# A change to a kernel

A Trainium2 kernel in raw Bass. Each change is traced through the code before it is run; then its result is given, and at the end why.

## The inputs

From the reference program:

~~~python
D_MODEL = 1024
BATCH = 1
SEQ = 256
DEPTH = 2
N_MIXERS = 2
N_A = (DEPTH + 1) // 2
N_B = DEPTH // 2
LRU_WIDTH = D_MODEL
N_LRU_BLOCKS = 4
LRU_BLOCK = LRU_WIDTH // N_LRU_BLOCKS
CONV_WIDTH = 4
LRU_C = 8.0
A_MIN = 0.9
A_MAX = 0.999
HEAD_DIM = 64
N_HEADS = D_MODEL // HEAD_DIM
Q_BLOCK = 128
D_FF = int(math.ceil(8 * D_MODEL / 3 / 256)) * 256
RMS_EPS = 1e-6
DEPTH_2 = 1
MOBA_HEADS = 8
MOBA_HEAD_DIM = 64
MOBA_BLOCK = 256
MOBA_TOPK = 3
MOBA_Q_CHUNK = 64
DIFF_HEADS = 4
DIFF_HEAD_DIM = 64
ATTN_Q_BLOCK = 128
ROPE_THETA = 10000.0
N_GROUPS = 4
EXPERTS_PER_GROUP = 8
N_EXPERTS = N_GROUPS * EXPERTS_PER_GROUP
EXPERT_TOPK = 2
D_EXPERT = 512
NORM_EPS = 1e-6
NEG_INF = -1e30
MOBA_WIDTH = MOBA_HEADS * MOBA_HEAD_DIM
DIFF_QK_WIDTH = DIFF_HEADS * 2 * DIFF_HEAD_DIM
DIFF_V_WIDTH = DIFF_HEADS * 2 * DIFF_HEAD_DIM
_SEGMENTS = (MOBA_WIDTH, MOBA_WIDTH, MOBA_WIDTH, DIFF_QK_WIDTH, DIFF_QK_WIDTH, DIFF_V_WIDTH, D_MODEL, D_MODEL)
IN_WIDTH = sum(_SEGMENTS)
def setup_inputs(seed=0):
    out = dict(first_inputs(seed))
    for name, value in second_inputs(seed + 1).items():
        if name != "x":
            out[name + "_2"] = value
    return out
def setup_inputs(seed=0):
    import zlib
    import numpy as np
    out = dict(_drawn_inputs(seed))
    spreads = {}
    factors = {'lru_gate_b': 8.0,
     'b_ada_2': 3.224,
     'norm1_g_2': 8.0,
     'lambda_q1_2': 8.0,
     'lambda_k1_2': 8.0,
     'lambda_k2_2': 8.0,
     'diff_subln_g_2': 8.0,
     'norm2_g_2': 5.242,
     'b_group_2': 7.684,
     'b_expert_2': 8.0,
     'final_g_2': 2.949}
    for name, (base, spread) in spreads.items():
        noise = np.random.default_rng([zlib.crc32(name.encode()), seed]).standard_normal(out[name].shape)
        drawn = base * np.exp(spread * noise) if base else spread * noise
        out[name] = jnp.asarray(drawn.astype(out[name].dtype))
    for name, factor in factors.items():
        out[name] = (out[name] * factor).astype(out[name].dtype)
    return out
~~~

## The kernel

This version passes the check below. Parts that the changes do not touch are left out, as marked.

~~~python
from contextlib import ExitStack
import numpy as np
import concourse.bass as bass
from concourse import mybir
F32 = mybir.dt.float32
F32R = mybir.dt.float32r
BF16 = mybir.dt.bfloat16
I32 = mybir.dt.int32
ALU = mybir.AluOpType
ACT = mybir.ActivationFunctionType
AX_X = mybir.AxisListType.X
P = 128
SEQ = 256
D = 1024
KC = D // P
TC = SEQ // P
# ... lines 17 to 20 left out
HD = 64
N_EXP, N_GRP, GRP = 32, 4, 8
D_EXP = 512
EC = D_EXP // P
SLOTS = 2 * SEQ
# ... lines 26 to 31 stand in the diff
LAM_INIT = 0.2
HALF = KC // 2
C_ID, C_AFTER, C_BEFORE, C_ONES, C_ROT, C_STICK, C_NEG = 0, 128, 256, 384, 512, 640, 1024
C_IOTA = 1408
C_ROW = C_IOTA + GRP
N_CONST = C_ROW + 1
# ... lines 38 to 43 left out
RING = [n for n in UNITS if not n.startswith("ffn")]
PLACES = 3
UNIT = 4096
FFN_UNIT = 6144
MATRIX = 4096
EXPERT = 3 * MATRIX
EXPERT_SLOTS = 3
# ... lines 51 to 68 left out
SPLIT = ["km", "vm", "qd", "kd", "vd", "gm0", "gm1", "gd0", "gd1", "pm", "pd", "out0", "out1"]
# ... lines 70 to 74 left out
ADA_GROUP = 4
ADA_EARLY = 10
def program(nc, a, mod_dram, out):
    with ExitStack() as ctx:
        def sb(name, shape, dt=F32):
            return ctx.enter_context(nc.sbuf_tensor(name, shape, dt))
        def sem(name):
            return ctx.enter_context(nc.semaphore(name))
        with (nc.sbuf_tensor("parts", [P, EXPERT], F32R) as parts, nc.sbuf_tensor("parts_f", [P, EXPERT], F32R) as parts_f,
              nc.sbuf_tensor("parts_0", [P, UNIT], F32R) as parts_0, nc.sbuf_tensor("parts_1", [P, UNIT], F32R) as parts_1,
              nc.sbuf_tensor("parts_2", [P, UNIT], F32R) as parts_2):
            pass
        wbuf = sb("wbuf", [P, EXPERT_SLOTS * EXPERT])
        ring_f = wbuf[:, 3 * MATRIX:6 * MATRIX]
        ring_a = wbuf[:, 6 * MATRIX:9 * MATRIX]
        xT = sb("xT", [P, KC, SEQ])
        with nc.sbuf_tensor("big_parts", [P, 2048 + 9728], F32R) as big_parts:
            pass
# ... lines 93 to 98 stand in the diff
            pass
        rstd = sb("rstd", [P, SEQ])
        ada = sb("ada", [P, 48])
        gain = sb("gain", [P, 2, KC])
        small = sb("small", [P, 400])
        bias36 = sb("bias36", [P, N_GRP + N_EXP])
        info = sb("info", [1, 3 * N_EXP], I32)
        turned_mod = cols[:, R_CW:R_CW + 2 * KC]
        both_parts = small[:, 324:324 + N_ROUTE]
        before_half, ones_half, mask_half = count_half[:, 0:P], count_half[:, P:2 * P], count_half[:, 2 * P:2 * P + 2 * N_EXP]
        ps = ctx.enter_context(nc.psum_tensor("ps", [P, 8, 512], F32))
        ident = cst[:, C_ID:C_ID + P]
        after = cst[:, C_AFTER:C_AFTER + P]
        before = cst[:, C_BEFORE:C_BEFORE + P]
        ones = cst[:, C_ONES:C_ONES + P]
# ... lines 114 to 119 left out
        def flat(lo, n):
            return big[:, lo:lo + n]
        def fm(lo, k=KC):
# ... lines 123 to 149 left out
        rope = flat(TMP, 512)
        rope_t = flat(TMP + 512, 512)
        rope_u = flat(TMP + 1024, 512)
        ada_place = [wbuf[:, at:at + UNIT].rearrange("p (j f) -> p j f", j=ADA_GROUP) for at in (2 * MATRIX, 3 * MATRIX + FFN_UNIT)]
        c_row = wbuf[:, 6 * MATRIX - D:6 * MATRIX]
# ... lines 155 to 182 stand in the diff
        HI_AT = (FFN_UNIT, 0)
        X_AT = (MATRIX, FFN_UNIT + MATRIX)
        x_part = [parts_f[:, at:at + KC * SEQ].rearrange("p (k t) -> p k t", k=KC) for at in X_AT]
        merged_part = x_part
        qm_part = [region.rearrange("p (k t) -> p k t", k=4) for region in (big_parts[:, WORK:WORK + 1024], parts[:, 2 * MATRIX:2 * MATRIX + 1024])]
        qd_part = [parts[:, at:at + 1024].rearrange("p (k t) -> p k t", k=4) for at in (2 * MATRIX + 1024, 2 * MATRIX + 2048)]
# ... lines 189 to 224 left out
            sem(n) for n in ("osq_done", "osum_done", "oroot_done", "on_ready"))
        gate_done, gate_ev = sem("gate_done"), sem("gate_ev")
        merged_ready = sem("merged_ready")
        mod_stored, mod_turned, route_sum, route_shift = (sem(n) for n in ("mod_stored", "mod_turned", "route_sum", "route_shift"))
        part_done, part_ev, row_sq, half_ms, row_rstd, logit_read, zero_ready, h2_hi, h2_lo = (
# ... lines 230 to 237 stand in the diff
        def steps(name):
            return [sem(f"{name}_first"), sem(f"{name}_more")]
        xw_ready, gu_done, silu_done, hid_done, hidT_pe, hidT_ev, down_done, y_ev, comb_ready = (
            steps(n) for n in ("xw_ready", "gu_done", "silu_done", "hid_done", "hidT_pe", "hidT_ev", "down_done", "y_ev", "comb_ready"))
        more_done = sem("more_done")
        w_hi, w_lo, in_hi, in_lo = (sem(n) for n in ("w_hi", "w_lo", "in_hi", "in_lo"))
        rows_end, rows_kept, gate_in, final_in = (sem(n) for n in ("rows_end", "rows_kept", "gate_in", "final_in"))
# ... lines 245 to 247 left out
        def unit_view(name):
            at = RING.index(name) % PLACES * UNIT
# ... lines 250 to 255 left out
        def unit_parts(name):
            k = 4 if name[0] in "po" else KC
            hi, lo = HI_AT[SPLIT.index(name) % 2], (parts_0, parts_1, parts_2)[RING.index(name) % PLACES]
# ... lines 259 to 319 left out
        gu_place = [wbuf[:, s * EXPERT:s * EXPERT + 2 * MATRIX].rearrange("p (m k f) -> p m k f", m=2, k=KC) for s in range(EXPERT_SLOTS)]
        d_place = [kf(wbuf[:, s * EXPERT + 2 * MATRIX:(s + 1) * EXPERT], EC) for s in range(EXPERT_SLOTS)]
        def window(start, w):
            at = nc.s_assert_within(start + w * WIN, 0, SLOTS, skip_runtime_bounds_check_because="w * WIN is less than the expert's slots, which end by SLOTS, or w is 0")
            return bass.ds(at, WIN)
# ... lines 325 to 329 left out
        def load_gate_up(eng, s, e):
            for m, w in enumerate(("w_gate_2", "w_up_2")):
                eng.dma_start(gu_place[s][:, m], a[w][0, bass.ds(e, 1)].rearrange("e (p k) f -> p (e k) f", k=KC)).then_inc(gu_loaded[s], 16)
        def load_down(eng, s, e):
            eng.dma_start(d_place[s], a["w_down_2"][0, bass.ds(e, 1)].rearrange("e p k f -> p (e k) f")).then_inc(d_loaded[s], 16)
        block = ctx.enter_context(nc.Block())
        @block.sync
        def _(sp):
# ... lines 338 to 373 left out
            sp.dma_start(cst[:, 0:C_ONES], a["constants"][:, 0:C_ONES]).then_inc(const_in, 16)
            sp.dma_start(cst[:, C_ROT:], a["constants"][:, C_ROT:]).then_inc(const_in, 16)
            sp.dma_start(bias36[:], a["rows"][:, 0:N_GRP + N_EXP].to_broadcast([P, N_GRP + N_EXP])).then_inc(lam_in, 16)
            sp.dma_start(small[:, 0:4 * HD], a["rows"][:, N_GRP + N_EXP:].to_broadcast([P, 4 * HD])).then_inc(lam_in, 16)
# ... lines 378 to 390 left out
            load_gate_up(sp, 0, 0)
            sp.wait_ge(h_ready, 4 * KC)
            sp.dma_start(rope, a["rope"]).then_inc(rope_in, 16)
            for name in RING[RING.index("qd"):]:
# ... lines 395 to 404 stand in the diff
                sp.wait_ge(down_done[0], e + 1)
                load_down(sp, s, e + EXPERT_SLOTS)
            sp.wait_ge(mod_stored, 48)
            sp.wait_ge(spread_pe, 2)
            for h in range(2):
                sp.dma_start(gate_tile[h * WIN:(h + 1) * WIN], mod_dram[2:3, h * 512:(h + 1) * 512].to_broadcast([WIN, 512])).then_inc(gate_in, 16)
            sp.wait_ge(info_ready, 1)
# ... lines 412 to 416 left out
            sp.wait_ge(gu_done[0], e + 1)
            for j in range(LAST_PARTS):
                ks = slice(j * KC // LAST_PARTS, (j + 1) * KC // LAST_PARTS)
                for m, w in enumerate(("w_gate_2", "w_up_2")):
                    sp.dma_start(gu_place[s][:, m, ks], a[w][0, e].rearrange("(p k) f -> p k f", k=KC)[:, ks]).then_inc(last_loaded[j], 16)
            sp.wait_ge(down_done[0], e + 1 - EXPERT_SLOTS)
            load_down(sp, s, e)
            sp.wait_ge(gu_done[0], N_EXP + 1)
            sp.dma_start(final_row.rearrange("p h f -> p (h f)"), a["final_row"].to_broadcast([P, D])).then_inc(final_in, 16)
# ... lines 426 to 429 left out
            sp.wait_ge(stored, 16 * 2 * TC)
        @block.gpsimd
        def _(pool):
            wait_used(pool, f"ffn0_{FFN_STEPS - 1}")
            pool.dma_start(c_row, a["c_2"].to_broadcast([P, D])).then_inc(c_in, 16)
# ... lines 435 to 439 left out
            for v, at in enumerate((gain[:, 1], ada[:, 24:32], ada[:, 40:48])):
                pool.dma_start(mod_dram[v].rearrange("(k p) -> p k", p=P), at, allow_slow_non_contiguous=True).then_inc(mod_stored, 16)
            pool.wait_ge(mod_stored, 48)
            pool.dma_start(turned_mod.rearrange("p (v k) -> p v k", v=2), mod_dram[0:2].rearrange("v (p k) -> p v k", k=KC)).then_inc(mod_turned, 16)
            pool.wait_ge(av_done, PAIRS)
# ... lines 445 to 471 stand in the diff
            def link(ins):
                n_chain[0] += 1
                ins.then_inc(act_ch, 1)
                act.wait_ge(act_ch, n_chain[0])
# ... lines 476 to 482 left out
            def norm_root(n):
                act.wait_ge(sum_done, n + 1)
                link(nc.scalar.activation(rstd[:], ps[:, SUM_BANK[n], 0:SEQ], ACT.Ln, scale=1.0 / D, bias=eps_col))
                nc.scalar.activation(rstd[:], rstd[:], ACT.Exp, scale=-0.5).then_inc(root_done, 1)
            def norm_shift(n, shift):
                for k in range(KC):
                    act.wait_ge(h_part, KC * (n - 3) + k + 1)
                    nc.scalar.activation(hT[:, k], hT[:, k], ACT.Identity, bias=ada[:, shift + k:shift + k + 1]).then_inc(h_ready, 1)
            def copy_pair(name, dst, func=ACT.Copy, scale=1.0):
                wait_tile(act, name)
                nc.scalar.activation(dst, bank(name), func, scale=scale).then_inc(evac_sem(name), 1)
# ... lines 494 to 502 left out
            nc.scalar.activation(small[:, 272:280], small[:, 272:280], ACT.Ln, bias=1.0).then_inc(sp8_ready, 1)
            def split_g(slot, loads):
                act.wait_ge(fi_loaded[slot], 32 * loads)
                nc.scalar.activation(fg_part[0], ffn_views(slot)[0], ACT.Copy).then_inc(fg_hi, 1)
            def split_u(slot):
                nc.scalar.activation(fu_part[0], ffn_views(slot)[1], ACT.Copy).then_inc(fu_hi, 1)
# ... lines 509 to 543 left out
            for hf in range(2):
                act.wait_ge(tanh_kept, hf + 1)
                half = tb[:, HALF * hf:HALF * hf + HALF]
                nc.scalar.activation(half, half, ACT.Sqrt).then_inc(mult_done, 1)
            def ffn_norm(n, layer):
                norm_square(n)
                norm_root(n)
                for k in range(KC):
                    act.wait_ge(h_part, KC * layer + k + 1)
                    nc.scalar.activation(h_part_of[0][:, k], hT[:, k], ACT.Copy).then_inc(fh_hi, 1)
# ... lines 554 to 639 left out
            for b in range(4):
                nc.scalar.activation(x_part[0][:, 2 * b:2 * b + 2], hT[:, 2 * b:2 * b + 2], ACT.Copy).then_inc(fh_hi, 1)
# ... lines 642 to 665 left out
            def pt_copy(u):
# ... lines 667 to 669 left out
                nc.scalar.activation(ptb[u % 2], ps[:, 2 + u % 2, 0:384], ACT.Copy).then_inc(pt_evac, 1)
            def av_copy(c):
                act.wait_ge(av_done, c + 1)
                nc.scalar.activation((qm_part[0] if c < 4 else qd)[:, c % 4], ps[:, 6 + c % 2, 0:256], ACT.Copy).then_inc(av_evac, 1)
            def gate(c):
                act.wait_ge(gate_done, c + 1)
                nc.scalar.activation((gm if c < 4 else gd)[:, 2 * (c % 4):2 * (c % 4) + 2], ps[:, c % 2, :], ACT.Tanh, scale=0.5).then_inc(gate_ev, 1)
# ... lines 677 to 698 left out
            nc.scalar.activation(sums, sums, ACT.Exp, scale=-0.5).then_inc(oroot_done, 1)
            for i in range(2):
                act.wait_ge(on_ready, i + 1)
                nc.scalar.activation(qd_part[0][:, 2 * i:2 * i + 2], qd[:, 2 * i:2 * i + 2], ACT.Copy).then_inc(in_hi, 1)
            hi_unit("out0")
            for i in range(4):
                act.wait_ge(merged_ready, i + 1)
                nc.scalar.activation(merged_part[0][:, 2 * i:2 * i + 2], gm[:, 2 * i:2 * i + 2], ACT.Copy).then_inc(in_hi, 1)
            hi_unit("out1")
            order = (0, 2, 1, 3)
            for i, q in enumerate(order):
                act.wait_ge(htok_pe, i + 1)
# ... lines 711 to 714 left out
            act.wait_ge(row_sq, 4)
            for c in range(TC):
                ins = nc.scalar.activation(small[:, 294 + c:295 + c], small[:, 289 + 2 * c:290 + 2 * c], ACT.Ln, scale=1.0 / D, bias=small[:, 292 + c:293 + c])
            link(ins)
            nc.scalar.activation(small[:, 294:296], small[:, 294:296], ACT.Exp, scale=-0.5).then_inc(row_rstd, 1)
# ... lines 720 to 727 stand in the diff
                                           bias=small[:, 96 + c:97 + c], accum_out=small[:, 110 + c:111 + c])
            ins.then_inc(gexp_done, 1)
            for q in range(4):
# ... lines 731 to 751 stand in the diff
                    act.wait_ge(more_done, before_more + w + 1)
                act_window(0, e)
            act.add_instruction(mybir.InstLoadActFuncSet(name=nc.get_next_instruction_name(), act_func_set_id=EXP_LN_TABLE, ins=[], outs=[]))
            for c in range(TC):
# ... lines 756 to 762 left out
                nc.scalar.activation(small[:, 294 + c:295 + c], small[:, 294 + c:295 + c], ACT.Exp, scale=-0.5).then_inc(fin_rstd, 1)
        @block.vector
        def _(dve):
            n_chain = [0]
            def link(ins):
                n_chain[0] += 1
                ins.then_inc(dve_ch, 1)
                dve.wait_ge(dve_ch, n_chain[0])
# ... lines 771 to 779 left out
            nc.vector.memset(ones, 1.0).then_inc(ones_ready, 1)
# ... lines 781 to 798 left out
            def subtract(lo, whole, hi, hi_sem, count, done):
                dve.wait_ge(hi_sem, count)
                nc.vector.tensor_tensor(lo, whole, hi.bitcast(F32), ALU.subtract).then_inc(done, 1)
# ... lines 802 to 888 left out
            def lo_half(name, i):
                hi, lo = (halves(v)[i] for v in unit_parts(name))
# ... lines 891 to 923 left out
            def ada_product(u, j):
                w, at = ada_place[u % 2][:, j], ADA_GROUP * u + j
# ... lines 926 to 1055 left out
            for i in range(4):
# ... lines 1057 to 1059 left out
                nc.vector.scalar_tensor_tensor(out=g2, in0=g2, scalar=1.0, in1=bank(f"ym{i}").rearrange("p (k t) -> p k t", k=2), op0=ALU.add, op1=ALU.mult).then_inc(evac_sem(f"ym{i}"), 1)
# ... lines 1061 to 1066 left out
            for i in range(4):
# ... lines 1068 to 1071 left out
                nc.vector.scalar_tensor_tensor(out=g2, in0=g2, scalar=1.0, in1=bank(f"yd{i}").rearrange("p (k t) -> p k t", k=2), op0=ALU.add, op1=ALU.mult).then_inc(evac_sem(f"yd{i}"), 1)
                wait_evac(dve, f"yd{i}")
                nc.vector.tensor_tensor(gm[:, 2 * i:2 * i + 2], gm[:, 2 * i:2 * i + 2], g2, ALU.add).then_inc(merged_ready, 1)
# ... lines 1075 to 1087 left out
            def sm(lo, n=1):
                return small[:, lo:lo + n]
# ... lines 1090 to 1095 left out
            for h in range(2):
                rows = slice(h * WIN, (h + 1) * WIN)
# ... lines 1098 to 1100 left out
            V.memset(zero_half, 0.0).then_inc(zero_ready, 1)
            dve.wait_ge(row_sq, 2)
            V.tensor_scalar(sm(292, 2), sm(288, 4).rearrange("p (c h) -> p h c", c=TC)[:, 0], 1.0 / D, EPS, ALU.mult, ALU.add).then_inc(half_ms, 1)
            dve.wait_ge(part_done, 1)
            V.tensor_copy(part_logits, ps[:, 4, 0:SEQ]).then_inc(part_ev, 1)
# ... lines 1106 to 1114 left out
            V.tensor_scalar(sm(96, 2), sm(GMAX, 2), -1.0, None, ALU.mult).then_inc(gmax_done, 1)
# ... lines 1116 to 1133 left out
            V.tensor_tensor(sm(112, 2), sm(T2, 2), sm(118, 2), ALU.subtract).then_inc(m2_ready, 1)
            first_max(own, GRP, T2, own, 116)
            for lo, chosen in ((O1, first), (O2, own)):
                ins = V.tensor_tensor(spread_out(lo), chosen.unsqueeze(2).to_broadcast([P, TC, N_GRP, GRP]), group_of, ALU.mult)
            link(ins)
            V.tensor_tensor(mask_half, sm(O1, 64), sm(O2, 64), ALU.add).then_inc(mask_ready, 1)
# ... lines 1140 to 1157 stand in the diff
            link(V.reciprocal(sm(154, 2), sm(154, 2)))
            link(V.tensor_tensor(sm(156, 2), sm(154, 2), sm(114, 2), ALU.mult))
            for i, lo in enumerate((384, 386, 154, 156)):
                for c in range(TC):
                    ins = V.tensor_scalar(spread[:, i // 2, (i % 2) * SEQ + c * P:(i % 2) * SEQ + (c + 1) * P], ident, sm(lo + c), None, ALU.mult)
            ins.then_inc(spread_ready, 1)
            link(V.tensor_tensor(sm(32, 32), sm(32, 32), sm(START, 32), ALU.subtract))
# ... lines 1165 to 1177 stand in the diff
            link(ins)
# ... lines 1179 to 1190 stand in the diff
                    ins = V.scalar_tensor_tensor(out=(comb, comb_t)[i][q], in0=slot_bc[:, i * SEQ:(i + 1) * SEQ], scalar=row_slot[:, bass.ds(at, 1)],
                                                 in1=weight_bc[:, i * SEQ:(i + 1) * SEQ], op0=ALU.is_equal, op1=ALU.mult)
                ins.then_inc(comb_ready[q], 1)
                dve.wait_ge(comb_ready[q], 2 * count + (1 if q else 2))
# ... lines 1195 to 1201 stand in the diff
                    dve.wait_ge(more_done, before_more + w + 1)
                dve_window(0, e, e)
            def add_rows(c, hf):
                at = x_tok[:, c, hf * 512:(hf + 1) * 512]
                V.tensor_tensor(at, ps[:, 4 + 2 * c + hf, :], at, ALU.add).then_inc(fin_add, 1)
            def half_mean(c):
                dve.wait_ge(fin_sq, 2 * c + 1)
                V.tensor_scalar(small[:, 292 + c:293 + c], small[:, 288 + 2 * c:289 + 2 * c], 1.0 / D, EPS, ALU.mult, ALU.add).then_inc(fin_half, 1)
# ... lines 1210 to 1218 left out
            for c in range(TC):
                dve.wait_ge(fin_rstd, c + 1)
                dve.wait_ge(fin_add, 2 * TC)
                for hf in range(2):
                    at = (slice(None), c, slice(hf * 512, (hf + 1) * 512))
                    V.scalar_tensor_tensor(out=otok[at], in0=x_tok[at], scalar=small[:, 294 + c:295 + c], in1=final_row[:, hf], op0=ALU.mult, op1=ALU.mult).then_inc(fin_ev, 1)
        @block.tensor
        def _(pe):
            mm = nc.tensor.matmul
# ... lines 1228 to 1307 left out
            def ffn(layer):
                base = layer * FFN_STEPS
                def half(w, b, wait_rows):
# ... lines 1311 to 1355 left out
            def scores(c):
# ... lines 1357 to 1362 left out
                for lo, hi, ks, q0 in ((0, 256, 0, 0), (256, 384, P, P)):
                    for h in range(2):
                        rows = slice(h * HD, (h + 1) * HD)
# ... lines 1366 to 1441 left out
            def pair_scores(c):
# ... lines 1443 to 1445 left out
                for h in range(2):
                    rows = slice(h * HD, (h + 1) * HD)
                    mm(ps[:, 4 + h, 0:128], q[rows, c4, 0:P], k[rows, c4, 0:P], start=True, stop=True)
                for h in range(2):
                    rows = slice(h * HD, (h + 1) * HD)
# ... lines 1451 to 1519 left out
            for i in range(4):
                if i == 2:
                    pe.wait_ge(route_sum, 1)
                    mm(ps[:, 7, 0:N_ROUTE], ones, small[:, 160:160 + N_ROUTE], start=True, stop=True).then_inc(route_shift, 1)
# ... lines 1524 to 1530 left out
            for b in range(4):
# ... lines 1532 to 1536 left out
                for c in range(TC):
                    for k in range(2 * b, 2 * b + 2):
                        ins = nc.tensor.transpose(ps[:, 2 * c + k // 4, (k % 4) * P:(k % 4 + 1) * P], xT[:, k, c * P:(c + 1) * P], ident)
                    if b % 2 == 1:
                        ins.then_inc(htok_pe, 1)
            pe.wait_ge(part_ev, 1)
            for c in range(TC):
# ... lines 1544 to 1581 stand in the diff
                        rows = slice(h * WIN, (h + 1) * WIN)
                        ins = mm(ps[:, 4 + 2 * c + h, :], comb[q][rows, c * P:(c + 1) * P], yE[q][rows, :], start=False, stop=stop, skip_group_check=True)
                    if stop:
                        ins.then_inc(y2_done, 1)
# ... lines 1586 to 1605 stand in the diff
                for i, j in enumerate((0, 1, 0, 1)):
                    for h in range(2):
                        ins = mm(ps[h * WIN:(h + 1) * WIN, 2, :], hidT[:, j, (i // 2) * WIN:(i // 2 + 1) * WIN], d_place[s][:, i, h * 512:(h + 1) * 512],
                                 start=(i == 0), stop=(i == EC - 1))
                ins.then_inc(down_done[q], 1)
            def expert(e, s, loads):
                def combine_previous():
                    pe.wait_ge(y_ev[0], e + 1)
                    pe.wait_ge(comb_ready[0], 2 * e + 1)
                    combine(0)
                n_more, before_more = more_windows(pe, e)
                with pe.If(n_more > 0), pe.Fori(0, n_more) as w:
                    pe.wait_ge(y_ev[0], e + 1)
                    pe_window(1, before_more + w, s, loads, lambda: None)
                    pe.wait_ge(y_ev[1], before_more + w + 1)
                    pe.wait_ge(comb_ready[1], 2 * (before_more + w) + 2)
# ... lines 1622 to 1632 stand in the diff
def constant_arrays():
    i = np.arange(P)
    table = np.zeros((P, N_CONST), np.float32)
    table[:, C_ID:C_ID + P] = np.eye(P)
    table[:, C_AFTER:C_AFTER + P] = np.where(i[:, None] >= i[None, :], -1.0, 0.0)
    table[:, C_BEFORE:C_BEFORE + P] = i[:, None] < i[None, :]
    table[:, C_ONES:C_ONES + P] = 1.0
    half = HD // 2
# ... lines 1641 to 1655 left out
    slots = np.broadcast_to(np.arange(SLOTS, dtype=np.float32), (P, SLOTS)).copy()
# ... lines 1657 to 1690 left out
~~~

## The check

Each version is built for the chip and then run in the instruction-level simulator with its race detector on. The run must end, and the outputs must be finite and agree with the reference within bounds. A version can fail by a data race, a semaphore race, a deadlock, NaN or inf, wrong values, a read of memory that it has not written, or a refusal by the build. The simulator fills memory that was never written with NaN and refuses most reads of bytes that still belong to an earlier tile.

## Change 1, to the kernel above

~~~diff
--- before.py
+++ after.py
@@ -26,6 +26,7 @@
 SC = SLOTS // P
 WIN = 64
 SLOT_PAD = SLOTS + WIN
+FIRST = 256
 EPS = 1e-6
 SCALE = HD ** -0.5
 NEG = -1e30
@@ -93,6 +94,8 @@
         with nc.sbuf_tensor("big_half", [P, 2 * (2048 + 9728)], BF16) as big_half:
             pass
         big = sb("big", [P, 2048 + 9728])
+        with nc.sbuf_tensor("cst_parts", [P, N_CONST], F32R) as cst_parts:
+            pass
         cst = sb("cst", [P, N_CONST])
         cols = sb("cols", [P, N_ROWS_A + N_ROWS_B])
         with nc.sbuf_tensor("rstd_half", [P, 2 * SEQ], BF16) as count_half:
@@ -155,28 +158,32 @@
         pbuf = [flat(TMP + 384 * i, 384) for i in range(2)]
         ptb = [flat(TMP + 768 + 384 * i, 384) for i in range(2)]
         h2tok = flat(2048, 2048).rearrange("p (c f) -> p c f", c=TC)
-        h2_part = [big_parts[:, lo:lo + 2048].rearrange("p (c f) -> p c f", c=TC) for lo in (0, 2048)]
-        pick = big_parts[:, 4096:5120].rearrange("p (c s) -> p c s", c=TC)
+        h2_low = big_parts[:, 2048:4096].rearrange("p (c f) -> p c f", c=TC)
+        h2_high = big_parts[:, 5120:5120 + KC * SLOT_PAD].rearrange("p (k s) -> p k s", k=KC)[:, :, FIRST:FIRST + TC * P]
+        pick = [region.rearrange("p (c s) -> p c s", c=TC) for region in (big_parts[:, 4096:4608], cst_parts[:, C_STICK:C_STICK + 512])]
         x_tok = xT.rearrange("p k t -> p (k t)").rearrange("p (c f) -> p c f", c=TC)
         def turned_at(rows, q):
             return rows[:, q // 2].rearrange("t (k p) -> t p k", k=KC)[:, (q % 2) * (P // 2):(q % 2 + 1) * (P // 2)]
+        def high_at(q):
+            return h2_high[:, :, q // 2 * P:(q // 2 + 1) * P].rearrange("t k p -> t p k")[:, (q % 2) * (P // 2):(q % 2 + 1) * (P // 2)]
         gate_tile = flat(10752, 512)
         final_row = wbuf[:, 2 * EXPERT:2 * EXPERT + D].rearrange("p (h f) -> p h f", h=2)
-        part_logits = flat(9728, SEQ)
-        zero_half = big_half[:, 2 * 10752:2 * 10752 + 512]
-        slot_no = flat(5120, SLOTS)
-        pick_t = flat(5632, SLOTS)
+        part_logits = flat(5120, SEQ)
+        zero_half = big_half[:, 2 * 512:2 * 512 + 512]
+        slot_no = flat(9728, SLOTS)
+        pick_t = flat(10240, FIRST)
         xs = flat(5120, KC * SLOT_PAD).rearrange("p (k s) -> p k s", k=KC)
         spread = flat(10752, 1024).rearrange("p (j t) -> p j t", j=2)
         slot_bc, weight_bc = flat(9728, 512), flat(10240, 512)
         xw = [flat(2048 + i * KC * WIN, KC * WIN).rearrange("p (k s) -> p k s", k=KC) for i in range(EXPERT_SLOTS)]
-        xw_more = flat(3584, KC * WIN).rearrange("p (k s) -> p k s", k=KC)
+        xw_more = flat(11264, KC * WIN).rearrange("p (k s) -> p k s", k=KC)
         silE, hidE = flat(4096, 256), flat(4352, 256)
+        first_silE, first_hidE = rstd[:], cst[:, C_STICK + 512:C_STICK + 768]
         hidT = flat(4608, 2 * P).rearrange("p (j s) -> p j s", j=2)
         yE = [flat(512 * q, 512) for q in range(2)]
         comb = [flat(1024 + 256 * q, SEQ) for q in range(2)]
         comb_t = [flat(1536 + 256 * q, SEQ) for q in range(2)]
-        row_slot, row_slot_t = flat(4864, SEQ // WIN * N_EXP), flat(1536, SEQ // WIN * N_EXP)
+        row_slot, row_slot_t = flat(4864, SEQ // WIN * N_EXP), flat(4608, SEQ // WIN * N_EXP)
         otok = flat(2048, 2048).rearrange("p (c f) -> p c f", c=TC)
         h2tok_square = flat(5120, 2048).rearrange("p (i f) -> p i f", i=4)
         w_route, route_t = (flat(TMP + 512 * i, KC * WIN).rearrange("p (k n) -> p k n", k=KC) for i in range(2))
@@ -230,8 +237,8 @@
             sem(n) for n in ("part_done", "part_ev", "row_sq", "half_ms", "row_rstd", "logit_read", "zero_ready", "h2_hi", "h2_lo"))
         logit_done, gexp_done, gmax_done, e2_done, m2_ready, mask_ready, pos_done = (
             sem(n) for n in ("logit_done", "gexp_done", "gmax_done", "e2_done", "m2_ready", "mask_ready", "pos_done"))
-        htok_pe, htok_ev, pick_ready, spread_ready, gather_pe, gather_ev, spread_pe, spread_ev = (
-            sem(n) for n in ("htok_pe", "htok_ev", "pick_ready", "spread_ready", "gather_pe", "gather_ev", "spread_pe", "spread_ev"))
+        htok_pe, first_gu, pick_ready, spread_ready, gather_pe, gather_ev, spread_pe, spread_ev = (
+            sem(n) for n in ("htok_pe", "first_gu", "pick_ready", "spread_ready", "gather_pe", "gather_ev", "spread_pe", "spread_ev"))
         info_ready = sem("info_ready")
         gu_loaded = [sem(f"gu_loaded{i}") for i in range(EXPERT_SLOTS)]
         d_loaded = [sem(f"d_loaded{i}") for i in range(EXPERT_SLOTS)]
@@ -395,10 +402,11 @@
                 load_unit(name)
             wait_used(sp, "pd")
             load_down(sp, 0, 0)
+            load_down(sp, 2, 2)
             wait_used(sp, "out1")
-            for e in range(1, EXPERT_SLOTS):
-                load_gate_up(sp, e, e)
-                load_down(sp, e, e)
+            load_gate_up(sp, 1, 1)
+            load_down(sp, 1, 1)
+            load_gate_up(sp, 2, 2)
             def load_next(e, s):
                 sp.wait_ge(gu_done[0], e + 1 + EXPERT_SLOTS)
                 load_gate_up(sp, s, e + EXPERT_SLOTS)
@@ -445,27 +453,30 @@
             pool.dma_start(w_route, a["w_route"].rearrange("p (k n) -> p k n", k=KC)).then_inc(route_in, 16)
             pool.wait_ge(x_ready, 4 * 6)
             pool.dma_start(slot_no, a["slot_numbers"]).then_inc(slotno_in, 16)
-            for i, q in enumerate((0, 2, 1, 3)):
-                pool.wait_ge(h2_hi, i + 1)
-                nc.gpsimd.tensor_tensor(turned_at(h2_part[1], q), turned_at(h2tok, q), turned_at(h2_part[0], q).bitcast(F32), ALU.subtract).then_inc(h2_lo, 1)
             pool.wait_ge(info_ready, 1)
+            n_more = pool.value_load(info[0:1, N_EXP:N_EXP + 1], min_val=0, max_val=SEQ // WIN - 1)
+            with pool.If(n_more > 0), pool.Fori(0, n_more) as w:
+                pool.wait_ge(gather_ev, KC)
+                pool.wait_ge(spread_pe, 2)
+                nc.gpsimd.tensor_copy(xw_more, xs[:, :, window(0, w + 1)]).then_inc(xw_ready[1], 1)
+                pool.wait_ge(more_done, w + 1)
+            pool.wait_ge(info_ready, 2)
             def expert(e, s):
                 start = start_of(pool, e)
                 n_more, before_more = more_windows(pool, e)
                 with pool.If(n_more > 0), pool.Fori(0, n_more) as w:
-                    pool.wait_ge(gather_ev, KC)
+                    pool.wait_ge(gather_ev, 2 * KC)
                     pool.wait_ge(rows_end, 1)
                     nc.gpsimd.tensor_copy(xw_more, xs[:, :, window(start, w + 1)]).then_inc(xw_ready[1], 1)
                     pool.wait_ge(more_done, before_more + w + 1)
-                pool.wait_ge(gather_ev, KC)
+                pool.wait_ge(gather_ev, 2 * KC)
                 pool.wait_ge(rows_end, 1)
                 pool.wait_ge(gu_done[0], e + 1)
                 nc.gpsimd.tensor_copy(xw[s], xs[:, :, window(start, 0)]).then_inc(xw_ready[0], 1)
-            with pool.Fori(0, N_EXP // EXPERT_SLOTS) as j:
-                for s in range(EXPERT_SLOTS):
-                    expert(EXPERT_SLOTS * j + s, s)
-            for e in range(N_EXP - N_EXP % EXPERT_SLOTS, N_EXP):
-                expert(e, e % EXPERT_SLOTS)
+            with pool.Fori(0, (N_EXP - 2) // EXPERT_SLOTS) as j:
+                for i in range(1, EXPERT_SLOTS + 1):
+                    expert(EXPERT_SLOTS * j + i, i % EXPERT_SLOTS)
+            expert(N_EXP - 1, (N_EXP - 1) % EXPERT_SLOTS)
         @block.scalar
         def _(act):
             n_chain = [0]
@@ -720,8 +731,7 @@
             act.wait_ge(row_rstd, 1)
             for i, q in enumerate(order):
                 rows, scale = ps[:, q, :].rearrange("t (p k) -> t p k", k=KC), small[:, 294 + q // 2:295 + q // 2]
-                nc.scalar.activation(turned_at(h2tok, q), rows, ACT.Identity, scale=scale)
-                nc.scalar.activation(turned_at(h2_part[0], q), rows, ACT.Identity, scale=scale).then_inc(h2_hi, 1)
+                nc.scalar.activation(high_at(q), rows, ACT.Identity, scale=scale).then_inc(h2_hi, 1)
             for c in range(TC):
                 act.wait_ge(gmax_done, 1)
                 ins = nc.scalar.activation(small[:, 100 + 4 * c:104 + 4 * c], small[:, 36 * c:36 * c + 4], ACT.Exp,
@@ -731,21 +741,33 @@
                 nc.scalar.activation(x_tok[:, q // 2, (q % 2) * 512:(q % 2 + 1) * 512], ps[:, q, :], ACT.Copy).then_inc(rows_kept, 1)
             act.wait_ge(m2_ready, 1)
             nc.scalar.activation(small[:, 114:116], small[:, 112:114], ACT.Exp).then_inc(e2_done, 1)
+            nc.scalar.activation(small[:, 388:389], ones[:, 0:1], ACT.Silu)
             act.wait_ge(mod_turned, 16)
-            for k in range(KC):
-                act.wait_ge(gather_pe, k + 1)
-                nc.scalar.activation(xs[:, k, 0:SLOTS], ps[:, k % 4, :], ACT.Identity, scale=turned_mod[:, k:k + 1],
-                                     bias=turned_mod[:, KC + k:KC + k + 1]).then_inc(gather_ev, 1)
+            def gathered(half):
+                for k in range(KC):
+                    b = (4 + k // 2, (3, 1, 2, 0)[k // 2])[half]
+                    act.wait_ge(gather_pe, KC * half + k // 2 * 2 + 2)
+                    nc.scalar.activation(xs[:, k, half * FIRST:(half + 1) * FIRST], ps[:, b, k % 2 * 256:(k % 2 + 1) * 256], ACT.Identity,
+                                         scale=turned_mod[:, k:k + 1], bias=turned_mod[:, KC + k:KC + k + 1]).then_inc(gather_ev, 1)
+            gathered(0)
+            act.wait_ge(first_gu, 1)
+            nc.scalar.activation(first_silE, ps[:, 0, 0:256], ACT.Silu).then_inc(silu_done[0], 1)
+            act.wait_ge(pick_ready, 2 * TC)
             act.wait_ge(spread_pe, 1)
-            nc.scalar.activation(slot_bc, ps[:, 0, :], ACT.Identity, bias=1.0).then_inc(spread_ev, 1)
+            nc.scalar.activation(slot_bc, ps[:, 1, :], ACT.Identity, bias=1.0).then_inc(spread_ev, 1)
             act.wait_ge(spread_pe, 2)
-            nc.scalar.activation(weight_bc, ps[:, 1, :], ACT.Copy).then_inc(spread_ev, 1)
-            act.wait_ge(info_ready, 1)
+            nc.scalar.activation(weight_bc, ps[:, 2, :], ACT.Copy).then_inc(spread_ev, 1)
             def act_window(q, count):
                 act.wait_ge(gu_done[q], count + (1 if q else 1 + EXPERT_SLOTS))
                 nc.scalar.activation(silE, ps[:, 0, 0:256], ACT.Silu).then_inc(silu_done[q], 1)
-            nc.scalar.activation(small[:, 388:389], ones[:, 0:1], ACT.Silu)
-            with act.Fori(0, N_EXP) as e:
+            act.wait_ge(info_ready, 1)
+            n_more = act.value_load(info[0:1, N_EXP:N_EXP + 1], min_val=0, max_val=SEQ // WIN - 1)
+            with act.If(n_more > 0), act.Fori(0, n_more) as w:
+                act_window(1, w)
+                act.wait_ge(more_done, w + 1)
+            gathered(1)
+            act.wait_ge(info_ready, 2)
+            with act.Fori(1, N_EXP) as e:
                 n_more, before_more = more_windows(act, e)
                 with act.If(n_more > 0), act.Fori(0, n_more) as w:
                     act_window(1, before_more + w)
@@ -1140,18 +1162,28 @@
             dve.wait_ge(gexp_done, 1)
             dve.wait_ge(pos_done, 1)
             START = 0
-            link(V.tensor_tensor_scan(sm(32, 32), cst[:, C_ONES:C_ONES + 32], ps[:, 0, 64:96], 0.0, ALU.mult, ALU.add))
-            link(V.tensor_tensor(sm(START, 32), sm(32, 32), ps[:, 0, 64:96], ALU.subtract))
+            at = ps[:, 5, :]
+            link(V.tensor_tensor_scan(sm(32, 32), cst[:, C_ONES:C_ONES + 32], at[:, 64:96], 0.0, ALU.mult, ALU.add))
+            link(V.tensor_tensor(sm(START, 32), sm(32, 32), at[:, 64:96], ALU.subtract))
             places = by_chunk(320, N_EXP)
-            link(V.tensor_tensor(places, ps[:, 0, 0:64].rearrange("p (c n) -> p c n", c=TC), sm(START, 32).unsqueeze(1).to_broadcast([P, TC, N_EXP]), ALU.add))
+            link(V.tensor_tensor(places, at[:, 0:64].rearrange("p (c n) -> p c n", c=TC), sm(START, 32).unsqueeze(1).to_broadcast([P, TC, N_EXP]), ALU.add))
             chosen = sm(O1, 128).rearrange("p (o n) -> p o n", o=2)
             link(V.tensor_tensor(chosen, chosen, sm(320, 64).unsqueeze(1).to_broadcast([P, 2, 64]), ALU.mult))
             link(V.reduce_sum(sm(384, 4), sm(O1, 128).rearrange("p (o n) -> p o n", o=4), AX_X))
             dve.wait_ge(slotno_in, 16)
-            for c in range(TC):
-                link(V.tensor_scalar(pick_t, slot_no, sm(384 + c), None, ALU.is_equal))
-                V.scalar_tensor_tensor(out=pick[:, c], in0=slot_no, scalar=sm(386 + c), in1=pick_t, op0=ALU.is_equal, op1=ALU.add).then_inc(pick_ready, 1)
-                dve.wait_ge(pick_ready, c + 1)
+            def pick_half(half):
+                for c in range(TC):
+                    slots = slot_no[:, half * FIRST:(half + 1) * FIRST]
+                    link(V.tensor_scalar(pick_t, slots, sm(384 + c), None, ALU.is_equal))
+                    V.scalar_tensor_tensor(out=pick[half][:, c], in0=slots, scalar=sm(386 + c), in1=pick_t, op0=ALU.is_equal, op1=ALU.add).then_inc(pick_ready, 1)
+                    dve.wait_ge(pick_ready, TC * half + c + 1)
+            pick_half(0)
+            for q in range(4):
+                c = q // 2
+                dve.wait_ge(h2_hi, (1, 3, 2, 4)[q])
+                dve.wait_ge(rows_kept, q + 1)
+                V.scalar_tensor_tensor(out=turned_at(h2_low, q), in0=ps[:, q, :].rearrange("t (p k) -> t p k", k=KC), scalar=small[:, 294 + c:295 + c],
+                                       in1=high_at(q).bitcast(F32), op0=ALU.mult, op1=ALU.subtract).then_inc(h2_lo, 1)
             dve.wait_ge(e2_done, 1)
             link(V.tensor_scalar(sm(154, 2), sm(114, 2), 1.0, None, ALU.add))
             link(V.tensor_tensor(sm(154, 2), sm(154, 2), sm(110, 2), ALU.mult))
@@ -1165,13 +1197,12 @@
             link(V.tensor_scalar(sm(96, 32), sm(32, 32), float(WIN), None, ALU.is_gt))
             for w in range(2, SEQ // WIN):
                 link(V.scalar_tensor_tensor(out=sm(96, 32), in0=sm(32, 32), scalar=float(w * WIN), in1=sm(96, 32), op0=ALU.is_gt, op1=ALU.add))
+            V.tensor_copy(info[:, 32:64], small[0:1, 96:128]).then_inc(info_ready, 1)
+            pick_half(1)
             link(V.tensor_tensor_scan(sm(128, 32), cst[:, C_ONES:C_ONES + 32], sm(96, 32), 0.0, ALU.mult, ALU.add))
             link(V.tensor_tensor(sm(128, 32), sm(128, 32), sm(96, 32), ALU.subtract))
             V.tensor_copy(info[:, 0:32], small[0:1, 0:32])
-            V.tensor_copy(info[:, 32:64], small[0:1, 96:128])
             V.tensor_copy(info[:, 64:96], small[0:1, 128:160]).then_inc(info_ready, 1)
-            dve.wait_ge(gather_pe, KC)
-            V.memset(xs[:, :, SLOTS:], 0.0).then_inc(rows_end, 1)
             for w in range(SEQ // WIN):
                 V.tensor_scalar(row_slot_t[:, w * N_EXP:(w + 1) * N_EXP], sm(START, 32), row_no, float(w * WIN + 1), ALU.add, ALU.add)
                 ins = V.tensor_scalar(sm(160 + w * N_EXP, 32), sm(32, 32), float(-w * WIN), row_no, ALU.add, ALU.is_gt)
@@ -1179,12 +1210,8 @@
             link(V.tensor_tensor(row_slot, row_slot_t, sm(160, 128), ALU.mult))
             V.memset(yE[0], 0.0).then_inc(y_ev[0], 1)
             V.memset(comb[0], 0.0).then_inc(comb_ready[0], 1)
-            dve.wait_ge(info_ready, 1)
-            dve.wait_ge(spread_ev, 2)
-            dve.wait_ge(gate_in, 32)
-            def dve_window(q, count, at):
-                dve.wait_ge(silu_done[q], count + 1)
-                V.tensor_tensor(hidE, silE, ps[:, 0, 256:512], ALU.mult).then_inc(hid_done[q], 1)
+            V.memset(xs[:, :, SLOTS:], 0.0).then_inc(rows_end, 1)
+            def rest_of_window(q, count, at):
                 dve.wait_ge(hidT_pe[q], count + 1)
                 V.tensor_copy(hidT, ps[:, 1, 0:2 * P].rearrange("p (j s) -> p j s", j=2)).then_inc(hidT_ev[q], 1)
                 for i in range(2):
@@ -1195,7 +1222,21 @@
                 V.tensor_tensor(comb[q], comb[q], comb_t[q], ALU.add).then_inc(comb_ready[q], 1)
                 dve.wait_ge(down_done[q], count + 1)
                 V.tensor_tensor(yE[q], ps[:, 2, :], gate_tile, ALU.mult).then_inc(y_ev[q], 1)
-            with dve.Fori(0, N_EXP) as e:
+            def dve_window(q, count, at):
+                dve.wait_ge(silu_done[q], count + 1)
+                V.tensor_tensor(hidE, silE, ps[:, 0, 256:512], ALU.mult).then_inc(hid_done[q], 1)
+                rest_of_window(q, count, at)
+            dve.wait_ge(silu_done[0], 1)
+            V.tensor_tensor(first_hidE, first_silE, ps[:, 0, 256:512], ALU.mult).then_inc(hid_done[0], 1)
+            dve.wait_ge(spread_ev, 2)
+            dve.wait_ge(gate_in, 32)
+            dve.wait_ge(info_ready, 2)
+            n_more = dve.value_load(info[0:1, N_EXP:N_EXP + 1], min_val=0, max_val=SEQ // WIN - 1)
+            with dve.If(n_more > 0), dve.Fori(0, n_more) as w:
+                dve_window(1, w, nc.s_assert_within((w + 1) * N_EXP, 0, SEQ // WIN * N_EXP - 1, skip_runtime_bounds_check_because="w + 1 is less than the windows of a whole sequence"))
+                dve.wait_ge(more_done, w + 1)
+            rest_of_window(0, 0, 0)
+            with dve.Fori(1, N_EXP) as e:
                 n_more, before_more = more_windows(dve, e)
                 with dve.If(n_more > 0), dve.Fori(0, n_more) as w:
                     dve_window(1, before_more + w, nc.s_assert_within(e + (w + 1) * N_EXP, 0, SEQ // WIN * N_EXP - 1, skip_runtime_bounds_check_because="w + 1 is less than the windows of a whole sequence"))
@@ -1544,38 +1585,46 @@
                 ins = mm(ps[:, 5, N_ROUTE * c:N_ROUTE * (c + 1)], part_logits[:, c * P:(c + 1) * P], both_parts, start=True, stop=True)
             ins.then_inc(logit_done, 1)
             pe.wait_ge(logit_read, 1)
-            pe.wait_ge(zero_ready, 1)
-            for b in range(4, 8):
-                mm(ps[:, b, :], zero_half[:, 0:P], zero_half, start=True, stop=False, skip_group_check=True)
-            pe.wait_ge(rows_kept, 4)
             pe.wait_ge(mask_ready, 1)
-            at, m0, m1 = ps[:, 0, :], mask_half[:, 0:N_EXP], mask_half[:, N_EXP:]
+            at, m0, m1 = ps[:, 5, :], mask_half[:, 0:N_EXP], mask_half[:, N_EXP:]
             mm(at[:, 0:64], before_half, mask_half, start=True, stop=False, skip_group_check=True)
             mm(at[:, 32:64], ones_half, m0, start=False, stop=True, skip_group_check=True)
             mm(at[:, 64:96], ones_half, m0, start=False, stop=False, skip_group_check=True)
             mm(at[:, 64:96], ones_half, m1, start=False, stop=True, skip_group_check=True).then_inc(pos_done, 1)
-            def gather(k, c):
-                for i, part in enumerate(h2_part):
-                    ins = mm(ps[:, k % 4, :], part[:, c, k * P:(k + 1) * P], pick[:, c], start=(c == 0 and i == 0), stop=(c == TC - 1 and i == 1))
+            def rows_high(k, c):
+                return h2_high[:, k, c * P:(c + 1) * P]
+            def rows_low(k, c):
+                return h2_low[:, c, k * P:(k + 1) * P]
+            def first_half(k):
+                return ps[:, 4 + k // 2, k % 2 * 256:(k % 2 + 1) * 256]
+            pe.wait_ge(h2_hi, 4)
+            for c in range(TC):
+                pe.wait_ge(pick_ready, c + 1)
+                for k in range(KC):
+                    mm(first_half(k), rows_high(k, c), pick[0][:, c], start=(c == 0 and k % 2 == 0), stop=False, skip_group_check=True)
+            for c in range(TC):
+                pe.wait_ge(h2_lo, 2 * c + 2)
+                for k in range(KC):
+                    ins = mm(first_half(k), rows_low(k, c), pick[0][:, c], start=False, stop=(c == TC - 1), skip_group_check=True)
+                    if c == TC - 1:
+                        ins.then_inc(gather_pe, 1)
+            def gate_up_product(k, rows, s):
+                for h in range(2):
+                    at = ps[h * WIN:(h + 1) * WIN, 0, :].rearrange("p (m f) -> p m f", m=2)
+                    ins = mm(at, rows, gu_place[s][:, :, k, h * 256:(h + 1) * 256], start=(k == 0), stop=(k == KC - 1))
                 return ins
-            pe.wait_ge(h2_lo, 4)
-            pe.wait_ge(pick_ready, 1)
-            for k in range(4):
-                gather(k, 0)
-            pe.wait_ge(pick_ready, 2)
-            for k in range(4):
-                gather(k, 1).then_inc(gather_pe, 1)
-            for k in range(4, KC):
-                pe.wait_ge(gather_ev, k - 3)
-                gather(k, 0)
-                gather(k, 1).then_inc(gather_pe, 1)
+            pe.wait_ge(rows_kept, 4)
+            pe.wait_ge(gu_loaded[0], 32)
+            for k in range(KC):
+                pe.wait_ge(gather_ev, k + 1)
+                ins = gate_up_product(k, xs[:, k, 0:WIN], 0)
+            ins.then_inc(first_gu, 1)
             pe.wait_ge(spread_ready, 1)
             for q in range(2):
-                pe.wait_ge(gather_ev, 5 + q)
-                mm(ps[:, q, :], ones, spread[:, q], start=True, stop=True).then_inc(spread_pe, 1)
-            pe.wait_ge(gather_ev, KC)
-            pe.wait_ge(spread_ev, 2)
-            pe.wait_ge(info_ready, 1)
+                mm(ps[:, 1 + q, :], ones, spread[:, q], start=True, stop=True).then_inc(spread_pe, 1)
+            pe.wait_ge(zero_ready, 1)
+            for b in range(4, 8):
+                mm(ps[:, b, :], zero_half[:, 0:P], zero_half, start=True, stop=False, skip_group_check=True)
             def combine(q, stop=False):
                 for c in range(TC):
                     for h in range(2):
@@ -1586,20 +1635,20 @@
                 return ins
             def pe_window(q, count, s, loads, between):
                 x = xw_more if q else xw[s]
-                pe.wait_ge(xw_ready[q], count + 1)
+                pe.wait_ge(xw_ready[q], count + (1 if q else 0))
                 if loads is not None:
                     pe.wait_ge(gu_loaded[s], 32 * loads)
                 for k in range(KC):
                     if loads is None and k * LAST_PARTS % KC == 0:
                         pe.wait_ge(last_loaded[k * LAST_PARTS // KC], 32)
-                    for h in range(2):
-                        at = ps[h * WIN:(h + 1) * WIN, 0, :].rearrange("p (m f) -> p m f", m=2)
-                        ins = mm(at, x[:, k], gu_place[s][:, :, k, h * 256:(h + 1) * 256], start=(k == 0), stop=(k == KC - 1))
+                    ins = gate_up_product(k, x[:, k], s)
                 ins.then_inc(gu_done[q], 1)
                 between()
+                down_part(q, count, s, loads, hidE)
+            def down_part(q, count, s, loads, hidden):
                 pe.wait_ge(hid_done[q], count + 1)
                 for j in range(2):
-                    ins = nc.tensor.transpose(ps[:, 1, j * P:(j + 1) * P], hidE[:, j * P:(j + 1) * P], ident)
+                    ins = nc.tensor.transpose(ps[:, 1, j * P:(j + 1) * P], hidden[:, j * P:(j + 1) * P], ident)
                 ins.then_inc(hidT_pe[q], 1)
                 pe.wait_ge(d_loaded[s], 16 * (N_EXP // EXPERT_SLOTS + 1 if loads is None else loads))
                 pe.wait_ge(hidT_ev[q], count + 1)
@@ -1622,11 +1671,34 @@
                     combine(1).then_inc(more_done, 1)
                 pe_window(0, e, s, loads, combine_previous)
             nc.tensor.nop().then_inc(gu_done[0], EXPERT_SLOTS)
-            with pe.Fori(0, N_EXP // EXPERT_SLOTS) as j:
-                for s in range(EXPERT_SLOTS):
-                    expert(EXPERT_SLOTS * j + s, s, j + 1)
-            for e in range(N_EXP - N_EXP % EXPERT_SLOTS, N_EXP):
-                expert(e, e % EXPERT_SLOTS, e // EXPERT_SLOTS + 1 if e < N_EXP - 1 else None)
+            pe.wait_ge(info_ready, 1)
+            n_more = pe.value_load(info[0:1, N_EXP:N_EXP + 1], min_val=0, max_val=SEQ // WIN - 1)
+            with pe.If(n_more > 0), pe.Fori(0, n_more) as w:
+                pe.wait_ge(hid_done[0], 1)
+                pe.wait_ge(spread_ev, 2)
+                pe.wait_ge(y_ev[0], 1)
+                pe_window(1, w, 0, 1, lambda: None)
+                pe.wait_ge(y_ev[1], w + 1)
+                pe.wait_ge(comb_ready[1], 2 * w + 2)
+                combine(1).then_inc(more_done, 1)
+            nc.tensor.nop().then_inc(gu_done[0], 1)
+            pe.wait_ge(pick_ready, 2 * TC)
+            for k in range(KC):
+                if k == 2:
+                    pe.wait_ge(spread_ev, 2)
+                if k == 6:
+                    pe.wait_ge(hid_done[0], 1)
+                b = (3, 1, 2, 0)[k // 2]
+                for i, (rows, c) in enumerate(((rows_high, 0), (rows_high, 1), (rows_low, 0), (rows_low, 1))):
+                    ins = mm(ps[:, b, k % 2 * 256:(k % 2 + 1) * 256], rows(k, c), pick[1][:, c], start=(i == 0), stop=(i == 3))
+                ins.then_inc(gather_pe, 1)
+            pe.wait_ge(gather_ev, 2 * KC)
+            down_part(0, 0, 0, 1, first_hidE)
+            pe.wait_ge(info_ready, 2)
+            with pe.Fori(0, (N_EXP - 2) // EXPERT_SLOTS) as j:
+                for i in range(1, EXPERT_SLOTS + 1):
+                    expert(EXPERT_SLOTS * j + i, i % EXPERT_SLOTS, j + i // EXPERT_SLOTS + 1)
+            expert(N_EXP - 1, (N_EXP - 1) % EXPERT_SLOTS, None)
             pe.wait_ge(y_ev[0], N_EXP + 1)
             pe.wait_ge(comb_ready[0], 2 * N_EXP + 1)
             combine(0, stop=True)
~~~

### Trace

1. Hunks in order.
- FIRST = 256.
- `cst_parts`, an F32R alias of `cst`.
- New places in `big`: h2_low 2048:4096, h2_high in slots 256:512 of each xs row, pick[0] 4096:4608, pick[1] cst 640:1152, part_logits 5120:5376, zero_half floats 512:768, slot_no 9728:10240, pick_t 10240:10496, xw_more 11264:11776, first_silE on rstd, first_hidE cst 1152:1408, row_slot_t 4608:4736.
- Semaphore htok_ev becomes first_gu.
- SP: `load_down(sp, 2, 2)` moves before `wait_used(sp, "out1")`.
- Pool: the subtraction goes, expert 0 is peeled.
- ACT: h2_high only, gather in two halves, first silu, peeled extra windows.
- DVE: positions from bank 5, pick_half, h2_low, early info_ready, peeled expert 0.
- PE: first half gathered in banks 4-7, gate/up straight from xs, second half in banks 3,1,2,0, peeled loop.

2. Aliases. `cst_parts` has the size of `cst` and is released just before `cst` is allocated, the same form as big_parts before big. pick[1] ends at 1152, first_hidE runs 1152:1408, and C_IOTA starts at 1408. Both overwrite only the C_STICK and C_NEG tables, whose attention use precedes routing. C_ROW and the iota survive.

3. Does h2_high collide with xs? xs row k is 5120+576k. h2_high row k is its columns 256:512, and `gathered(0)` writes columns 0:256. part_logits is row 0, columns 0:256; its PE reads precede logit_done, and PE's later products come in order before gather_pe. `gathered(1)` overwrites h2_high row k only after gather_pe reaches 8+k//2*2+2: k=0 needs 10, k=5 needs 14, k=7 needs 16. PE reads row k only for product k, so the overwrite follows the last read. The tail memset covers columns 512:576, outside both.

4. part_logits might overlap h2tok_square[:,0]. The code that writes the row squares is left out. If they go there, DVE's `dve.wait_ge(row_sq, 2)` stands before the copy and covers the first two, and the rest lie above 5376. Closed as far as printed.

5. slot_no and slot_bc share 9728, and pick_t lies in weight_bc. ACT has `act.wait_ge(pick_ready, 2 * TC)` before either write, so all four picks are complete. spread 10752:11776 is overwritten by gate_tile and xw_more; SP and Pool both wait for spread_pe 2. rstd holds before_half, ones_half and mask_half; silu writes it after first_gu, later than those matmuls in PE order. The Trainium skill (TensorE page) states that matmuls complete in program order.

6. High/low split. ACT's order 0,2,1,3 gives h2_hi values 1,3,2,4 for q=0..3, the tuple DVE waits on. DVE also waits for rows_kept q+1, so ACT has left bank q before DVE reads it. Views agree: feature k*128+p sits at h2_low[c, kP+p] and h2_high[k, cP+p]. Both operands and pick are F32R.

7. Bank accumulation, first half. Bank 4 holds k=0 (0:256) and k=1 (256:512). For c=0, k=0 has start=True and clears the bank's bits. k=1 with start=False finds clear bits and overwrites. c=1 and both low passes add. The PSUM page of the Trainium skill gives this rule for disjoint columns. Bank 5 held the positions; DVE's three reads precede pick_ready 1, which PE awaits. ACT reads a bank only when both its gather_pe increments have landed (k=0 waits 2, k=7 waits 8). Zeroing of banks 4-7 comes after gather_ev 8 was waited for in the gate/up loop.

8. Banks 0-3 afterwards. Gate/up in bank 0 follows rows_kept 4 and h2_lo 4. Spread fills banks 1 and 2. The second gather takes bank 3 at once, bank 1 at k=2 after spread_ev 2, bank 2 likewise, and bank 0 at k=6 after hid_done[0] 1, by when silu and the product have read it. Within the pair, k odd uses start=True again on the same bank. This clears the bits of the even k, but that group has already finished, and its data stays. The bank is then read by ACT after both.

9. Does `nc.tensor.nop().then_inc(gu_done[0], 1)` falsely signal? The PSUM page warns that a nop's increment is not completion. The threshold 4 frees gate/up slot 0 for SP. SP first passes `sp.wait_ge(spread_pe, 2)`, attached to a matmul later than the first gate/up, so those reads are complete. With extra windows, PE waited on y_ev[1], which follows their products. Pool e=3 also meets 4, but expert 0 never reads xw[0].

10. Counters. gu_done[0] is 4 before expert 1, so act_window(0,1) waits 5, and expert e gives 4+e, as before. xw_ready[0] is e after Pool's e-th copy, and PE waits count+0. silu, hid, hidT and down are 1 after expert 0. y_ev[0] is 1 by memset, 2 after expert 0, and combine_previous at e=1 wants 2. comb_ready[0] is 3 then, wanted 3. At e=31: y_ev 32, comb 63; the final waits 33 and 65 are met by expert 31 itself. Fori 0..9 with i=1..3 covers 1..30; i=3 gives loads j+2, right for expert 3. Slot 1 has 11 down loads for expert 31.

11. Extra windows of expert 0. At most 3, reading slots up to 256, all in the first half. silE and hidE (4096:4608) overlay pick[0], whose last reader precedes gu_done[1]. hidT overlays row_slot_t, already consumed under link. yE[1] overlays zero_half, read before. h2_low is untouched, since xw_more moved away. xw writes at 2048.. wait for gather_ev 16. info[32:64] is written before info_ready 1; starts and prefixes are read only after 2.

12. Deadlock order. DVE issues info_ready 1, picks half 1, info_ready 2, both memsets, then waits silu_done. ACT gives silu before needing pick_ready 4 and spread_pe. PE's spread needs only spread_ready. ACT's extra windows precede gathered(1), and PE has the same order. down_part comes after gather_ev 16, where DVE sits in rest_of_window. No cycle.

13. `load_down(sp, 2, 2)` writes wbuf 32768:36864, ring place 2, after pd is used but before out1. This is safe only if out0 and out1 occupy places 0 and 1. The RING list is left out; if pd sits in place 2, the two outs take places 0 and 1. The printed lines show no contradiction.

14. Forecast. No fault was established. The riskiest new access is the second gather's reuse of h2_high under xs, closed by `act.wait_ge(gather_pe, KC * half + k // 2 * 2 + 2)`. Residual doubt lies in the unseen ring order and in what lived at the moved addresses.

Verdict before the run: it passes the check (chance of passing: 75 in 100).

### Result

The version passed the check. It also gave the right result on a Trainium2 chip.

## Why change 1 passed

A near version failed with a data race:

~~~text
PsumBankConflict: PSUM bank conflict (core 0): DVE READ(ps) and the earlier Activation READ(ps) both use PSUM bank 0, partitions 0-31, and nothing orders them: the earlier instruction is Activation instruction #365 and engine DVE is only synchronized with Activation instructions through #364.
Prior Instruction I-1428 : ACT Activation out=[dt.float32@xT_set:[[2048, 128], [1, 512]]] in=[dt.float32@ps_set:[[4096, 128], [1, 512]], 0, 1, 0] func=ActivationFunctionType.Copy  update:S[rows_kept]++1
[cut]
~~~

From that version to this one:

~~~diff
--- before.py
+++ after.py
@@ -170,5 +170,5 @@
         final_row = wbuf[:, 2 * EXPERT:2 * EXPERT + D].rearrange("p (h f) -> p h f", h=2)
         part_logits = flat(5120, SEQ)
-        zero_half = big_half[:, 2 * 10752:2 * 10752 + 512]
+        zero_half = big_half[:, 2 * 512:2 * 512 + 512]
         slot_no = flat(9728, SLOTS)
         pick_t = flat(10240, FIRST)
@@ -746,6 +746,6 @@
             def gathered(half):
                 for k in range(KC):
-                    n, b = KC * half + k, (4 + k // 2, (3, 1, 2, 0)[k // 2])[half]
-                    act.wait_ge(gather_pe, n + 1)
+                    b = (4 + k // 2, (3, 1, 2, 0)[k // 2])[half]
+                    act.wait_ge(gather_pe, KC * half + k // 2 * 2 + 2)
                     nc.scalar.activation(xs[:, k, half * FIRST:(half + 1) * FIRST], ps[:, b, k % 2 * 256:(k % 2 + 1) * 256], ACT.Identity,
                                          scale=turned_mod[:, k:k + 1], bias=turned_mod[:, KC + k:KC + k + 1]).then_inc(gather_ev, 1)
@@ -753,4 +753,5 @@
             act.wait_ge(first_gu, 1)
             nc.scalar.activation(first_silE, ps[:, 0, 0:256], ACT.Silu).then_inc(silu_done[0], 1)
+            act.wait_ge(pick_ready, 2 * TC)
             act.wait_ge(spread_pe, 1)
             nc.scalar.activation(slot_bc, ps[:, 1, :], ACT.Identity, bias=1.0).then_inc(spread_ev, 1)
@@ -1181,4 +1182,5 @@
                 c = q // 2
                 dve.wait_ge(h2_hi, (1, 3, 2, 4)[q])
+                dve.wait_ge(rows_kept, q + 1)
                 V.scalar_tensor_tensor(out=turned_at(h2_low, q), in0=ps[:, q, :].rearrange("t (p k) -> t p k", k=KC), scalar=small[:, 294 + c:295 + c],
                                        in1=high_at(q).bitcast(F32), op0=ALU.mult, op1=ALU.subtract).then_inc(h2_lo, 1)
~~~

The version holds because bank q is handed from ScalarE to VectorE before VectorE reads it. VectorE now computes the low part straight from `ps[:, q, :]`. After its wait for `row_rstd`, ScalarE reads the rows in that bank twice: once for `high_at(q)` (`h2_hi`) and later for `x_tok` (`rows_kept`). `dve.wait_ge(h2_hi, (1, 3, 2, 4)[q])` covers only the first read. `dve.wait_ge(rows_kept, q + 1)` covers the second, since the copies run for q = 0 to 3.

The near version lacked that wait. Its message names a DVE READ against an Activation READ of bank 0, and the Activation instruction carries `S[rows_kept]++1`. VectorE was ordered only through #364, and the copy is #365. The DVE reader is likely the q = 0 `scalar_tensor_tensor`. The deciding rule is in the Trainium skill's PSUM page: two engines may not use one bank and quadrant at once, reads against reads included. The message applies it.

The other three differing edits guard further places; no run shows any of them failing alone. The paired `gather_pe` wait keeps ScalarE off a bank while the odd k is still being written. `act.wait_ge(pick_ready, 2 * TC)` keeps `slot_bc` and `weight_bc` off `slot_no` and `pick_t`. `zero_half` left floats 10752 on, where `spread` is written before the zeroing matmuls, now later, read it.

The trace in hindsight. The forecast was right. Step 6 decided it: it quoted the `rows_kept` q+1 wait and concluded that ScalarE has left bank q, which is the hazard the near version hit. Step 7 closed the paired reads and step 5 the `slot_no` overlay. Step 14 named the `h2_high` reuse as riskiest; the observed fault was in the reads of step 6.

Step 12 is false in "both memsets": DVE issues three there, on `yE[0]`, `comb[0]` and `xs[:, :, SLOTS:]`. No order depends on the count.

Step 6 also names the wrong feature. The read view `t (p k) -> t p k` places feature p*KC+k, not k*128+p, at `h2_low[c, kP+p]` and `h2_high[k, cP+p]`. Its conclusion that the two views agree still stands.

Steps 4 and 13 rested on left-out lines (the row squares, the `RING` list), as did step 11's "read only after 2", since SP waits only for `info_ready` 1 before lines not printed. The pass shows no fault there in the tested run.

To carry over. When a change lets a second engine read a PSUM bank directly, list every access the first engine still makes to that bank and quadrant, reads included, and check that each of them is ordered before or after the new read, not only the one whose result it uses.
